# A change to a kernel

A Trainium2 kernel in Tile. Each change is traced through the code before it is run; then its result is given, and at the end why.

## The inputs

From the reference program:

~~~python
D_MODEL = 1024
BATCH = 1
SEQ = 512
DEPTH = 2
GRID_W = 64
CTX_LEN = 256
N_MIXERS = 3
N_RET = len(range(0, DEPTH, N_MIXERS))
N_HG = len(range(1, DEPTH, N_MIXERS))
N_M2 = len(range(2, DEPTH, N_MIXERS))
NORM_EPS = 1e-6
RET_HEADS = 4
RET_DK = D_MODEL // RET_HEADS
RET_DV = 2 * RET_DK
RET_PROJ = 2 * RET_HEADS * RET_DK + 2 * RET_HEADS * RET_DV
RET_CHUNK = 64
ROPE_BASE = 10000.0
HG_DK = 128
HG_HEADS = D_MODEL // HG_DK
HG_PROJ = 5 * D_MODEL
HG_CHUNK = 32
M2_DINNER = 2 * D_MODEL
M2_HEADDIM = 64
M2_HEADS = M2_DINNER // M2_HEADDIM
M2_GROUPS = 4
M2_HPG = M2_HEADS // M2_GROUPS
M2_DSTATE = 128
M2_CONV_DIM = M2_DINNER + 2 * M2_GROUPS * M2_DSTATE
M2_PROJ = M2_DINNER + M2_CONV_DIM + 2 * M2_HEADS
M2_CONV_W = 3
M2_CHUNK = 64
FFN_HIDDEN = 2816
FFN_CONV_W = 3
kernel_name = 'hybrid_ret_hgrn2_ssd_prefix_dit'
~~~

The reference program's inputs, by name, type and shape:

~~~text
x: float32 [1, 512, 1024]
c: float32 [1, 1024]
ctx: float32 [1, 256, 1024]
c_ctx: float32 [1024]
ada_w: float32 [2, 1024, 6144]
ada_b: float32 [2, 6144]
norm_g: float32 [2, 4, 1024]
ret_w_in: float32 [1, 1024, 6144]
ret_w_out: float32 [1, 2048, 1024]
ret_decay: float32 [1, 2, 4]
ret_gn: float32 [1, 2048]
hg_w_in: float32 [1, 1024, 5120]
hg_w_out: float32 [1, 1024, 1024]
hg_lb: float32 [2, 1024]
hg_gn: float32 [1, 1024]
m2_w_in: float32 [0, 1024, 5184]
m2_w_out: float32 [0, 2048, 1024]
m2_conv_w: float32 [0, 3, 3072]
m2_conv_b: float32 [0, 3072]
m2_dt_bias: float32 [0, 2, 32]
m2_a_log: float32 [0, 2, 32]
m2_d: float32 [0, 32]
m2_gn: float32 [0, 2048]
ffn_w_up: float32 [2, 1024, 5632]
ffn_conv_w: float32 [2, 3, 2816]
ffn_conv_b: float32 [2, 2816]
ffn_w_down: float32 [2, 2816, 1024]
~~~

## The kernel

This version passes the check below. Parts that the changes do not touch are left out, as marked.

~~~python
from collections import deque
from contextlib import ExitStack
import numpy as np
import concourse.bass as bass
import concourse.tile as tile
from concourse import mybir
F32 = mybir.dt.float32
F32R = mybir.dt.float32r
U8 = mybir.dt.uint8
AF = mybir.ActivationFunctionType
ALU = mybir.AluOpType
P = 128
D = 1024
NF = 8
TL = 512
TC = 256
T = TL + TC
W = 256
EPS = 1e-6
FT = 22
TINY = 1e-37
LAT = slice(0, TL)
CTX = slice(TL, T)
# ... lines 24 to 29 stand in the diff
        pool = lambda name, **kw: es.enter_context(tc.tile_pool(name=name, bufs=1, **kw))
        self.cp = pool("const")
        self.wp = pool("weights")
        self.up = pool("acts")
        self.dp = pool("scratch", space=bass.MemoryType.DRAM)
        self.pm = pool("psum", space=bass.MemoryType.PSUM)
    def acc(self, name, n=512):
        return self.pm.tile([P, 512], F32, tag="mm", name=name, bufs=6)[:, :n]
    def sml(self, name, n=512):
        return self.pm.tile([P, 512], F32, tag="sc", name=name, bufs=2)[:, :n]
    def const(self, name, dt=F32, pool=None, eng=None):
        ap = self.t[name]
        tl = (pool or self.cp).tile(list(ap.shape), dt, name="c_" + name)
        (eng or self.nc.scalar).dma_start(tl, ap)
        return tl
    def split(self, hi, lo, raw, eng=None):
        self.nc.scalar.activation(hi, raw, AF.Copy)
        (eng or self.nc.vector).tensor_tensor(lo, raw, hi.bitcast(F32), ALU.subtract)
    def wraw(self, srcs, kn, n, name):
        raw = self.wp.tile([P, kn, n], F32, tag="raw", name="r" + name, bufs=2)
        o = 0
        for s in srcs:
            self.nc.sync.dma_start(raw[:, :, o : o + s.shape[2]], s)
            o += s.shape[2]
        return raw
    def weights(self, srcs, kn, n, name, eng=None):
        raw = self.wraw(srcs if isinstance(srcs, list) else [srcs], kn, n, name)
        hi = self.wp.tile([P, kn, n], F32R, tag="hi", name="h" + name, bufs=2)
        lo = self.wp.tile([P, kn, n], F32R, tag="lo", name="l" + name, bufs=2)
        step = 1 if n == 512 else 2
        for k in range(0, kn, step):
            ks = slice(k, k + step)
            self.split(hi[:, ks], lo[:, ks], raw[:, ks], eng)
        return hi, lo
    def mm3g(self, outs, ks):
        nc = self.nc
        n = 3 * len(ks)
        for o, s in outs:
            i = 0
            for lh, ll, rh, rl in ks:
                for a, b in ((lh, rh), (lh, rl), (ll, rh)):
                    nc.tensor.matmul(o, a, b[:, s], start=(i == 0), stop=(i == n - 1))
                    i += 1
                yield 3 * o.shape[1]
    def mm3(self, outs, ks):
        for _ in self.mm3g(outs, ks):
            pass
# ... lines 77 to 85 stand in the diff
        return r
    def setup(self):
        nc, cp = self.nc, self.cp
        cT = self.const("cT", eng=nc.sync)
        self.fold, self.ada_b, self.norm_g, self.sel = (self.const(c) for c in ("fold", "ada_b", "norm_g", "sel"))
        self.rsel, self.ident = self.const("rsel"), self.const("ident")
        self.ones = cp.tile([P, P], F32, name="ones")
        nc.vector.memset(self.ones, 1.0)
        self.sc = cp.tile([P, NF, 32], F32, name="sc")
        nc.vector.memset(self.sc, 0.0)
        nc.scalar.activation(self.sc[:, :, 0:2], cT, AF.Silu)
        nc.vector.tensor_scalar(self.norm_g, self.norm_g, -0.5 / D, None, ALU.mult)
        self.mod = [cp.tile([P, 6, NF, 2], F32, name=f"mod{i}") for i in range(2)]
        self.rows = cp.tile([P, 2, 256], F32, name="rows")
        self.eps = cp.tile([P, 1], F32, name="eps")
        nc.vector.memset(self.eps, EPS)
        self.mv = {}
        self.gains = {k: self.dp.tile([2, D], F32, name=f"gain{k[0]}{k[1]}") for k in ((0, 2), (0, 5), (1, 2), (1, 5))}
        self.fill, self.acc_due, self.fin_due = deque(), None, None
    def small_params(self, tmp):
        nc, cp = self.nc, self.cp
        dec = self.const("ret_decay", eng=nc.sync)
        mk = lambda nm: cp.tile([P, 8], F32, name="lg_" + nm)
        x = tmp("lgs")
        nx, e, z, z2, s, w = (x[:, 8 * j : 8 * j + 8] for j in range(6))
        self.ret_lg, self.ret_nlg = mk("lg"), mk("nlg")
# ... lines 112 to 116 left out
        nc.vector.tensor_tensor(w, nx, w, ALU.subtract)
        nc.vector.scalar_tensor_tensor(e, w, 1.0, e, ALU.add, ALU.mult)
        nc.vector.tensor_scalar(w, e, 2.0, None, ALU.add)
# ... lines 120 to 134 left out
        mk = lambda nm: cp.tile([P, NF], F32, name="lb_" + nm)
# ... lines 136 to 147 left out
    def ada_mm(self, nm, raw, c):
        nc = self.nc
        rows = self.rows[:, c % 2]
        ps = self.sml("ada" + nm, 256)
# ... lines 152 to 164 left out
    def ada_now(self, i, s, c, big):
        nm = f"{i}_{s}_{c}"
        raw = big([P, NF, 256], F32, "rada" + nm)
# ... lines 168 to 170 left out
        rows = self.ada_mm(nm, raw, c)
# ... lines 172 to 178 left out
    def ada(self, i, s, spread=False):
        nc = self.nc
        scr = self.dp.tile([1 if spread else 4, 2, D], F32, name=f"ascr{i}_{s}")
        rows = self.rows
        load = lambda c: self.wraw([self.ada_src(i, s, c)], NF, 256, f"ada{i}_{s}_{c}")
        def part(c):
            rw = self.ada_mm(f"{i}_{s}_{c}", load(c), c)
            for v in range(2):
                nc.scalar.dma_start(scr[:, v, c * 256 : c * 256 + 256], rw[v:P:32, :])
# ... lines 188 to 235 left out
        ps = self.sml(f"adag{i}_{s}", P)[0:16]
# ... lines 237 to 246 left out
    def filler(self, n):
        for _ in range(n):
            if self.fill:
                self.fill.popleft()()
            elif self.acc_due:
                self.acc_due()
                self.acc_due = None
            elif self.fin_due:
                self.fin_due()
                self.fin_due = None
# ... lines 257 to 267 left out
        return self.up.tile(shape, dt, tag="u", name=name, bufs=4)
    def new_u(self, name):
        return [self.ubuf([P, 4, T], F32R, f"u{name}{j}") for j in range(4)]
    def uhl(self, u, k, s=ALL):
        return u[k // 4][:, k % 4, s], u[2 + k // 4][:, k % 4, s]
    def norm_in(self, nm, chunk, hsrc, mods, u, big, tmp, late):
        nc = self.nc
        t0, v = chunk
        cs = slice(t0, t0 + W)
        pair = lambda x, p: x[:, 2 * p : 2 * p + 2]
        hx = big([P, NF + 4, W], F32, "hc" + nm)
        yield "new"
        hc, sums = hx[:, :NF], hx[:, NF:]
        nc.sync.dma_start(hc, hsrc.rearrange("(f p) t -> p f t", p=P)[:, :, cs])
        yield "dma"
        for p in range(4):
            q = pair(sums, p // 2) if p % 2 == 0 else tmp(f"qh{p}{nm}").rearrange("p (a t) -> p a t", a=2)
            nc.scalar.activation(q, pair(hc, p), AF.Square)
            if p % 2:
                nc.vector.tensor_tensor(pair(sums, p // 2), pair(sums, p // 2), q, ALU.add)
        yield "sq_h"
        ps = self.sml(f"npsh{nm}", W)
        nc.vector.tensor_tensor(pair(sums, 0), pair(sums, 0), pair(sums, 1), ALU.add)
        self.colsum(ps, [sums[:, j] for j in range(2)])
        r = tmp(f"rh{nm}")
        rb = self.rstd(r[:, :W], r[:, W:], ps, D).unsqueeze(1).broadcast_to([P, 2, W])
        yield "norm_h"
        for p in range(4):
            (nc.gpsimd if p > 1 else nc.vector).tensor_tensor(pair(hc, p), pair(hc, p), rb, ALU.mult)
        yield "unit"
        A = mods()
        for p in range(4):
            uu = [pair(u[j + p // 2][:, :, cs], p % 2) for j in (0, 2)]
            for f in range(2):
                x, a = hc[:, 2 * p + f], A[:, 2 * p + f, v : v + 1]
                nc.scalar.activation(uu[0][:, f], x, AF.Copy, scale=a)
                nc.vector.scalar_tensor_tensor(uu[1][:, f], x, a, uu[0][:, f].bitcast(F32), ALU.mult, ALU.subtract)
            yield f"u{p}"
        for p in range(4):
            self.modulate(pair(hc, p), pair(A, p), pair(late(), p), v)
            self.split(*(pair(u[j + p // 2][:, :, cs], p % 2) for j in (0, 2)), pair(hc, p))
        yield "late"
    def handover(self, nm, y, hsrc, gain, mods, u, hdst, nb, big, tmp):
        nc = self.nc
        per = y[0].shape[1]
        hx = [big([P, 3, D], F32, f"hx{nm}{j}") for j in range((nb + 2) // 3)]
        if nb % 3:
# ... lines 315 to 365 stand in the diff
            for x in g:
                if x == label:
                    break
    def modulate(self, x, A, B, v):
        for f in range(2):
            self.nc.gpsimd.tensor_scalar(x[:, f], x[:, f], A[:, f, v : v + 1], B[:, f, v : v + 1], ALU.mult, ALU.add)
    def evac(self, y, b, c, ps, first):
        per = y[0].shape[1]
        dst = y[b // per][:, b % per, c * 512 : c * 512 + 512]
        if first:
            self.nc.scalar.activation(dst, ps, AF.Copy)
# ... lines 377 to 442 stand in the diff
        wi = self.t["ret_w_in"].rearrange("(k p) n -> p k n", p=P)
        A = [self.ada_now(0, 1, c, big) for c in range(4)]
        B = [self.ada_now(0, 0, c, big) for c in range(4)]
        h = [self.norm_in(f"in{ci}", ch, self.t["hT"], lambda: self.modvec(0, "A1"), u, big, tmp,
                          lambda: self.mod[0][:, 0]) for ci, ch in enumerate(BOTH)]
        def go(*gs):
            for g in gs:
                next(g, None)
        ws = [None, None]
        def lw(z):
            raw = self.wraw([wi[:, :, 1024 * z : 1024 * z + 256]], NF, 256, f"rl{z}")
            hi = self.wp.tile([P, NF, 256], F32R, tag="hi", name=f"hrl{z}", bufs=2)
            lo = self.wp.tile([P, NF, 256], F32R, tag="lo", name=f"lrl{z}", bufs=2)
            ws[z] = (hi, lo)
            yield
            for k in range(0, NF, 2):
                ks = slice(k, k + 2)
                self.split(hi[:, ks], lo[:, ks], raw[:, ks], None if z == 0 and k > 2 else nc.gpsimd)
                yield
        w0, w1 = lw(0), lw(1)
        to, (h0, h1, h2) = self.to, h
        go(*A)
        for g in h:
            to(g, "new")
        go(*B)
        with self.tc.manual_schedule(engines={mybir.EngineType.Activation}):
            go(A[0], A[0], A[1])
            to(h0, "dma")
            go(A[1], A[0])
            to(h0, "sq_h")
            go(A[1])
            to(h0, "norm_h", "unit")
            go(A[2], A[2], A[3], w0, A[3], A[2])
# ... lines 476 to 487 left out
        bs = self.mod[0][:, 0]
        bx = tmp("bx", 256).rearrange("p (k m) -> p k m", m=32)
        wb = [self.cp.tile([P, 2, 2], F32, name=f"wb{z}") for z in range(2)]
        def wbias(z):
            ps = self.sml(f"wb{z}", 256)
            for n, w in enumerate(ws[z]):
# ... lines 494 to 497 left out
            rows = self.rows[:, z]
            nc.scalar.activation(rows, ps, AF.Copy)
            yield
            pt = self.sml(f"wbt{z}", 4)
            for m in range(2):
                nc.tensor.matmul(pt[:, 2 * m : 2 * m + 2], rows[:, m * P : m * P + P], self.fold, start=True, stop=True)
# ... lines 504 to 506 left out
            yield
        wbs = [wbias(z) for z in range(2)]
        def split_b():
            nc.vector.memset(bx, 0.0)
            nc.vector.tensor_copy(bx[:, :, 0:2], bs)
        def each(ps):
            for j in range(4):
                epi(j, ps[j], wb[j // 2][:, j % 2])
        hooks = {
            (0, 1): lambda: to(h1, "norm_h", "unit"),
            (0, 2): lambda: (to(h1, "u3"), to(h2, "norm_h", "unit"), go(B[0])),
            (0, 3): lambda: (go(B[1], B[0]), extra()),
            (1, 0): lambda: (go(B[2], B[1]), to(h2, "u3")),
            (1, 1): lambda: go(B[3], B[2]),
            (1, 2): lambda: (go(B[3]), split_b(), to(h0, "late")),
            (1, 3): lambda: go(wbs[0]),
# ... lines 523 to 529 stand in the diff
        nc, t, tc = self.nc, self.t, self.tc
        wi = t["ret_w_in"].rearrange("(k p) n -> p k n", p=P)
        wo = t["ret_w_out"].rearrange("(k p) n -> p k n", p=P)
        es = ExitStack()
        rp = es.enter_context(tc.tile_pool(name="ret", bufs=1))
        big = lambda s, dt, n: rp.tile(s, dt, tag="b", name=n, bufs=7)
        tmp = lambda n, w=TL, dt=F32: rp.tile([P, TL], dt, tag="t", name=n, bufs=7)[:, :w]
        ogd = [self.dp.tile([P, 4, T], F32, name=f"ogd{h}") for h in range(3)]
        def strips(h):
            T1 = rp.tile([P, 896], F32, tag="T1", name=f"T1_{h}")
            T2 = rp.tile([P, 640], F32, tag="T2", name=f"T2_{h}")
            gf, ngb = self.ret_lg[:, h : h + 1], self.ret_nlg[:, 4 + h : 5 + h]
            def piece(dst, base, g, mask):
                w = dst.shape[1]
                nc.gpsimd.iota(dst, [[1, w]], base=base, channel_multiplier=-1, allow_small_or_imprecise_dtypes=True)
                nc.scalar.activation(dst, dst, AF.Exp, scale=g)
                if mask:
                    nc.gpsimd.affine_select(dst, dst, [[mask, w]], ALU.is_ge, 0.0, base=mask * base,
                                            channel_multiplier=-mask)
            for dst, n, bf, bb, m in ((T1, 448, -384, -384, 1), (T2, 320, 128, -640, 0)):
                for o in range(0, dst.shape[1], n):
                    s = slice(o, o + n)
                    tb = tmp(f"tb{h}{n}{o}", n)
                    piece(dst[:, s], o + bf, gf, m)
                    piece(tb, o + bb, ngb, -m)
                    nc.gpsimd.tensor_tensor(dst[:, s], dst[:, s], tb, ALU.add)
            return T1, T2
        def proj(col0, ncols, name, epi):
            for c in range(0, ncols, 256):
                wh, wl = self.weights(wi[:, :, col0 + c : col0 + c + 256], NF, 256, f"{name}{c}")
                for m in range(2):
                    pl, pc = self.acc(f"{name}l{c}{m}"), self.acc(f"{name}c{c}{m}", TC)
                    ms = slice(m * P, m * P + P)
                    self.mm3([(pl, LAT), (pc, CTX)],
# ... lines 564 to 567 left out
        def rot(X, h, which, j, pl, wb=None):
# ... lines 569 to 580 left out
        def flat(X, h, which, j, pc, wb=None):
# ... lines 582 to 590 left out
        def qk(h):
            X = [big([P, 2, 2, T], F32R, f"qk{which}_{h}") for which in range(2)]
# ... lines 593 to 595 left out
            for which in range(2):
                proj(which * 1024 + h * 256, 256, f"qk{which}_{h}_",
                     lambda j, pl, pc, which=which: epi(which, j, pl, pc))
            return X
        def vproj(h):
            vh, vl = big([P, 6, 512], F32R, f"vh{h}"), big([P, 6, 512], F32R, f"vl{h}")
            c0 = 2048 + h * 512
            ws = [self.weights(wi[:, 4 * c : 4 * c + 4, c0 : c0 + 512], 4, 512, f"v{h}_{c}", None if h or c else nc.gpsimd)
                  for c in range(2)]
            def mm(ps, s, c):
                ss = slice(s * P, s * P + P)
                for k in range(4):
                    uh, ul = self.uhl(u, 4 * c + k, ss)
                    wh, wl = ws[c][0][:, k], ws[c][1][:, k]
# ... lines 610 to 612 left out
            def tok(s, ps=None):
# ... lines 614 to 618 left out
                sm = rp.tile([P, 2], F32, tag="vs", name=f"vs{h}_{s}", bufs=2)
# ... lines 620 to 624 left out
            pss = [self.acc(f"v{h}_{s}") for s in range(2)] if h == 0 else [None] * 2
# ... lines 626 to 632 left out
        def attend(h, q, k, v, T1, T2):
# ... lines 634 to 673 left out
            def squares(ts, width):
                sq = [tmp(f"sq{h}{width}{d}", width) for d in range(4)]
# ... lines 676 to 688 left out
            def step(i):
# ... lines 690 to 696 left out
        def gate(h, on):
            og = [big([P, 4, T], F32R, f"og{j}_{h}") for j in range(2)] if h == 3 else None
            late = []
            def epi(m, pl, pc):
# ... lines 701 to 705 left out
                def rest():
                    for sg, s in sgs:
                        nc.vector.scalar_tensor_tensor(on[:, m, s], sg, self.ret_gn[:, h * 4 + m : h * 4 + m + 1],
                                                       on[:, m, s], ALU.mult, ALU.mult)
                    if og:
                        self.split(og[0][:, m], og[1][:, m], on[:, m])
# ... lines 712 to 722 left out
        with tc.manual_schedule(engines={mybir.EngineType.SP}):
# ... lines 724 to 729 left out
            def part(j, ps, wb):
                (rot if ps.shape[1] == TL else flat)(X0, 0, j // 2, j % 2, ps, wb)
# ... lines 732 to 735 left out
        st = strips(0)
        q, k = X0
        v = vproj(0)
        for h in range(4):
            on = attend(h, q, k, v, *st)
            if h < 3:
                st = strips(h + 1)
# ... lines 743 to 751 left out
        for h in range(3):
            alloc = self.ubuf if h < 2 else big
            ogs.append([alloc([P, 4, T], F32R, f"ogr{j}_{h}") for j in range(2)])
            for k in range(4):
                self.split(ogs[h][0][:, k], ogs[h][1][:, k], ogf[h][:, k])
        ogs.append(og)
        y = [big([P, 3, D], F32, f"yr{j}") for j in range(2)]
        for c in range(2):
            outs = [self.acc(f"wo{c}{b}") for b in range(6)]
            for h in range(3):
                wh, wl = self.weights(wo[:, 4 * h : 4 * h + 4, c * 512 : c * 512 + 512], 4, 512, f"wo{c}{h}")
                for b, ps in enumerate(outs):
                    for k in range(4):
                        xh, xl = (ogs[h][z][:, k, b * P : b * P + P] for z in range(2))
                        for z, (l, r) in enumerate(((xh, wh), (xh, wl), (xl, wh))):
                            nc.tensor.matmul(ps, l, r[:, k], start=(h == 0 and k == 0 and z == 0),
                                             stop=(h == 2 and k == 3 and z == 2))
                    if h == 2:
                        self.evac(y, b, c, ps, True)
                self.filler(1 + (h == 1))
        self.ada_end()
        w = [self.weights(wo[:, 12:16, c * 512 : c * 512 + 512], 4, 512, f"wot{c}") for c in range(2)]
        outs = self.tail(w, lambda k: (og[0][:, k], og[1][:, k]), y, 6, lambda nb: mk(nb, y, big, tmp), nxt)
        es.close()
# ... lines 776 to 784 stand in the diff
        wd = t["ffn_w_down"][i].rearrange("(k p) n -> p k n", p=P)
        both = nb == 6
        width = T if both else TL
        toks = [LAT, CTX] if both else [LAT]
        es = ExitStack()
        fp = es.enter_context(self.tc.tile_pool(name=f"ffn{i}", bufs=1))
        cw, cb = self.const("conv_w", pool=fp), self.const("conv_b", pool=fp)
        big = lambda s, dt, n: fp.tile(s, dt, tag="b", name=n, bufs=7)
        banks = lambda: [(self.acc(f"f{self.uid()}", s.stop - s.start), s) for s in toks]
        def conv(mt, pa):
            c = fp.tile([P, T], F32, tag="c", name=f"c{i}{mt}", bufs=4)
            w = lambda j: cw[:, i, j, mt : mt + 1]
            for ps, s in pa:
                nc.scalar.activation(c[:, s], ps, AF.Identity, bias=cb[:, i, mt : mt + 1], scale=w(1))
                L = 64 if s is LAT else TC
                c3 = c[:, s].rearrange("p (r l) -> p r l", l=L)
                p3 = ps.rearrange("p (r l) -> p r l", l=L)
                nc.vector.scalar_tensor_tensor(c3[:, :, 1:], p3[:, :, : L - 1], w(0), c3[:, :, 1:],
                                               ALU.mult, ALU.add)
                nc.vector.scalar_tensor_tensor(c3[:, :, : L - 1], p3[:, :, 1:], w(2), c3[:, :, : L - 1],
                                               ALU.mult, ALU.add)
            nc.scalar.activation(c[:, :width], c[:, :width], AF.Gelu_apprx_tanh)
            return c
        def gated(c, pv, hi, lo):
            for ps, s in pv:
                nc.vector.tensor_tensor(c[:, s], ps, c[:, s], ALU.mult)
            self.split(hi, lo, c[:, :width])
        tmp = lambda n: fp.tile([P, T], F32, tag="c", name=n, bufs=4)[:, :TL]
        sizes = (6, 6, 6, 4)
        gts, y = [], []
        def gview(k, part):
            gt = gts[part]
            if k >= 4 and len(gt) == 2:
                gt.append(big([P, 4, T], F32R, f"gt{i}{part}2"))
            v = lambda hl: (gt[hl][:, k] if k < 4 else gt[2][:, hl * 2 + k - 4])[:, :width]
            return v(0), v(1)
        def down(part):
# ... lines 822 to 824 left out
            for c in range(2):
                outs = [self.acc(f"f{self.uid()}") for _ in range(nb)]
                for k1 in range(0, nt, 3):
                    wh, wl = self.weights(wd[:, k0 + k1 : k0 + k1 + 3, c * 512 : c * 512 + 512], 3, 512,
                                          f"d{i}{part}{c}{k1}")
                    for b, ps in enumerate(outs):
                        for k in range(3):
                            xh, xl = (z[:, b * P : b * P + P] for z in gview(k1 + k, part))
                            for z, (l, r) in enumerate(((xh, wh), (xh, wl), (xl, wh))):
                                nc.tensor.matmul(ps, l, r[:, k], start=(k1 + k == 0 and z == 0),
                                                 stop=(k1 + k == nt - 1 and z == 2))
                        if k1 + 3 == nt:
                            self.evac(y, b, c, ps, part == 0)
                self.filler(1)
        unit = 0
        for part, nt in enumerate(sizes):
            gts.append([big([P, 4, T], F32R, f"gt{i}{part}{j}") for j in range(2)])
            for pr in range(nt // 2):
# ... lines 843 to 846 left out
                else:
                    wa = self.weights(wu[:, :, m0 * P : m0 * P + 256], NF, 256, f"ua{i}_{m0}")
                    wv = self.weights(wu[:, :, FT * P + m0 * P : FT * P + m0 * P + 256], NF, 256, f"uv{i}_{m0}")
                    for m in range(2):
                        ms = slice(m * P, m * P + P)
                        pa, pv = banks(), banks()
                        self.mm3(pa, [(wa[0][:, k, ms], wa[1][:, k, ms], *self.uhl(u, k)) for k in range(NF)])
                        c = conv(m0 + m, pa)
                        self.mm3(pv, [(wv[0][:, k, ms], wv[1][:, k, ms], *self.uhl(u, k)) for k in range(NF)])
                        gated(c, pv, *gview(2 * pr + m, part))
                        self.filler(1)
                unit += 1
                if part and pr == 0:
                    down(part - 1)
        if nxt is None:
            self.ada_end()
        w = [self.weights(wd[:, FT - 4 : FT, c * 512 : c * 512 + 512], 4, 512, f"dt{i}{c}") for c in range(2)]
        outs = self.tail(w, lambda k: gview(k, 3), y, nb, lambda nb: mk(nb, y, big, tmp), nxt)
# ... lines 865 to 875 stand in the diff
        wo = t["hg_w_out"].rearrange("(k p) n -> p k n", p=P)
        es = ExitStack()
        hp = es.enter_context(tc.tile_pool(name="hgrn", bufs=1))
        ies = ExitStack()
        ip = ies.enter_context(tc.tile_pool(name="heads", bufs=1))
        tl = lambda shape, tag, name, bufs: ip.tile(shape, F32, tag=tag, name=name, bufs=bufs)
        tmp = lambda n, w=TL: hp.tile([P, TL], F32, tag="t", name=n, bufs=8)[:, :w]
        mf = tl([P, 7, P], "L", "mf", 3)
        nc.scalar.dma_start(mf, t["masks"])
        masks = hp.tile([P, 7, P], U8, name="masks")
        nc.vector.tensor_copy(masks, mf)
        ident = self.ident
        half = lambda n: hp.tile([P, 4, TL], F32, tag="og", name=n, bufs=2)
        og = [half(f"hog{j}") for j in range(2)]
# ... lines 890 to 892 left out
        def vpart(h, ss):
            if not ss[0]:
                vs[h] = (self.weights(wi[:, :, 3072 + P * h : 3072 + P * h + 256], NF, 256, f"hv{h}"), [])
            (wh, wl), out = vs[h]
            for s in ss:
                ps = self.acc(f"hv{h}{s}", 256)
                yield from self.mm3g([(ps, ALL)], [(*self.uhl(u, k, slice(s * P, s * P + P)), wh[:, k], wl[:, k])
                                                   for k in range(NF)])
                out.append(tl([P, 256], "v", f"hv{h}{s}", 9))
                nc.scalar.activation(out[-1], ps, AF.Copy)
        def project(h, z, outs=None, between=()):
            AK = hp.tile([P, 2, 2, T], F32, tag="AK", name=f"AK{h}", bufs=2)
            A, K = AK[:, 0], AK[:, 1]
            oml, lb = self.oml[:, h : h + 1], self.lb[:, h : h + 1]
            z.update(A=A, K=K)
            done = 0
            for j, k in ((1, 2), (0, 4)):
# ... lines 910 to 916 stand in the diff
                    else:
                        ms = slice(m * P, m * P + P)
                        o = [(self.acc(f"hp{self.uid()}"), LAT)]
                        if j:
                            o.append((self.acc(f"hp{self.uid()}", TC), CTX))
                        yield from self.mm3g(o, [(wh[:, k_, ms], wl[:, k_, ms], *self.uhl(u, k_)) for k_ in range(NF)])
                    done += 1
                    if j:
                        for ps, s in o:
                            nc.scalar.activation(A[:, m, s], ps, AF.Sigmoid)
                            nc.scalar.activation(K[:, m, s], ps, AF.Sigmoid, scale=-1.0)
                        nc.gpsimd.tensor_scalar(A[:, m], A[:, m], oml, lb, ALU.mult, ALU.add)
                    else:
                        s, ps = tmp(f"qg{h}{m}"), o[0][0]
# ... lines 931 to 936 left out
        def attend(h, z):
            A, K, q, g = z["A"], z["K"], z["q"], z["g"]
            v = lambda n: vs[h - h % 2][1][n][:, (h % 2) * P : (h % 2) * P + P]
            k0 = tmp(f"k0{h}")
            nc.gpsimd.tensor_tensor(k0, K[:, 0, LAT], K[:, 1, LAT], ALU.add)
            Q = tl([P, 2, TL], "Q", f"Q{h}", 2)
            nc.vector.tensor_tensor(Q[:, 0], q, A[:, 0, LAT], ALU.mult)
            nc.gpsimd.tensor_tensor(Q[:, 1], q, A[:, 1, LAT], ALU.mult)
            tots, cur = [A], A
            for li in range(7):
                n = T >> (li + 1)
                nt = tl([P, 2, n], f"T{li}", f"T{li}_{h}", 1 if li < 6 else 2)
                pr = cur.rearrange("p d (n l) -> p d n l", l=2)
                nc.gpsimd.tensor_tensor(nt, pr[:, :, :, 0], pr[:, :, :, 1], ALU.mult)
# ... lines 951 to 954 left out
            for n in range(4):
                for b in range(2):
                    rows = slice(64 * b, 64 * b + 64)
# ... lines 958 to 960 left out
            for b in range(2):
                rows = slice(64 * b, 64 * b + 64)
                nc.vector.tensor_tensor(DG[rows, :, rows], n4(ps)[rows, :, rows],
                                        ident[rows, rows].unsqueeze(1).broadcast_to([64, 4, 64]), ALU.mult)
            for li in range(7):
# ... lines 966 to 974 left out
                for X, d, hd in ((K, 0, 0), (K, 1, 1), (Q, 0, 1), (Q, 1, 0)):
                    nb = X.shape[2] // (2 * hh)
# ... lines 977 to 981 left out
                for n in range(4):
                    for b in range(2):
                        rows, cols = (slice(64 * z, 64 * z + 64) for z in (b, b ^ x))
                        nc.tensor.matmul(ck(ps, n)[rows, cols], ck(L[:, 0], n)[:, rows], ck(L[:, 1], n)[:, cols],
                                         start=True, stop=True, tile_position=(0, 64 * b))
                for b in range(2):
                    rows, cols = (slice(64 * z, 64 * z + 64) for z in (b, b ^ x))
# ... lines 989 to 992 left out
            order = ((4, 5, 0, 1, 2, 3), (5, 4, 3, 2, 1, 0))
# ... lines 994 to 1002 left out
            for d in range(2):
                st = tl([P, P], "s0", f"s0{h}{d}", 2)
# ... lines 1005 to 1067 left out
        for _ in chain(project(0, z, outs0), vpart(0, range(3))):
# ... lines 1069 to 1086 left out
        outs = self.tail(w, lambda k: (gh[1][:, k], gh[3][:, k]), y, 4, lambda nb: mk(nb, y, big, tmp), nxt, 1)
        es.close()
        return outs
    def run(self):
        with self.tc.manual_schedule(engines={mybir.EngineType.PE}):
            self.body()
# ... lines 1093 to 1101 left out
            def mk(nb, y, big, tmp):
                mods = lambda: (self.modvec(nxt[0], nxt[1]), self.mod[nxt[0]][:, nxt[2]])
                return self.handover(nm, y, hsrc, gain, mods, None if nxt is None else u(), hdst, nb, big, tmp)
# ... lines 1105 to 1110 left out
        outs = self.retention(u0, mk1, (lambda: self.ffn_lead(0), u1))
# ... lines 1112 to 1114 left out
        outs = self.ffn(0, outs, u1(), 6, mk2, (self.hgrn_lead, u2))
        self.ada(1, 5)
        outs = self.hgrn(outs, u2(), mk3, (lambda: self.ffn_lead(1), u3))
# ... lines 1118 to 1123 left out
        cs = np.stack([np.cos(ang.astype(np.float64)), np.sin(ang.astype(np.float64)) * sgn], 1)
# ... lines 1125 to 1181 left out
~~~

## The check

Each version is built for the chip and then run in the instruction-level simulator with its race detector on. The run must end, and the outputs must be finite and agree with the reference within bounds. A version can fail by a data race, a semaphore race, a deadlock, NaN or inf, wrong values, a read of memory that it has not written, or a refusal by the build. The simulator fills memory that was never written with NaN and refuses most reads of bytes that still belong to an earlier tile. Tile gives a tile its slot at its first write; tiles of one tag take their slots in the order in which the code first writes them, while other ready work may be reordered; a deadlock over slots is found when the kernel is built. The race detector takes semaphore waits and drains, with what follows from them, as order. Queue order serves between TensorE's matmuls and transposes, except in the row-tile case below; on another engine it does not order a compute instruction's write after an earlier compute instruction's read, whatever the distance. It also counts as data races, when nothing orders them, two engines on one PSUM bank and 32-partition quadrant, reads included; two matmuls from different row tiles of one tiling mode into one bank and quadrant; and two Pool instructions in which different Q7 cores both read or both write the same 16 partitions, the cores being counted from each operand's start partition. A wait on an engine's compute instruction covers its earlier compute instructions. Most reads of SBUF or PSUM bytes last written under another tensor's name are refused, padding included.

## Change 1, to the kernel above

~~~diff
--- before.py
+++ after.py
@@ -24,6 +24,35 @@
 ALL = slice(None)
 BOTH = [(0, 0), (256, 0), (512, 1)]
 LATENT = BOTH[:2]
+class Step:
+    def __init__(self, eng, cost, deps, rank, emit, slack):
+        self.eng, self.cost, self.deps, self.rank, self.emit, self.slack = eng, cost, deps, rank, emit, slack
+        self.end = None
+class Plan:
+    def __init__(self):
+        self.steps = []
+    def add(self, eng, cost, deps, rank, emit, slack=0.0):
+        self.steps.append(Step(eng, cost, list(deps), rank, emit, slack))
+        return self.steps[-1]
+    def run(self):
+        free = {"PE": 0.0, "ACT": 0.0, "DVE": 0.0, "SP": 0.0}
+        left = list(self.steps)
+        now = 0.0
+        while left:
+            ready = lambda s: max([d.end + 0.1 + s.slack for d in s.deps], default=0.0)
+            known = [s for s in left if all(d.end is not None for d in s.deps)]
+            for eng in free:
+                can = [s for s in known if s.eng == eng and ready(s) <= now and free[eng] <= now]
+                if can:
+                    s = min(can, key=lambda s: s.rank)
+                    s.emit()
+                    s.end = free[eng] = now + s.cost
+                    left.remove(s)
+                    known.remove(s)
+            known = [s for s in left if all(d.end is not None for d in s.deps)]
+            nxt = [max(ready(s), free[s.eng]) for s in known]
+            if left:
+                now = max(now, min(nxt))
 class Net:
     def __init__(self, es, tc, t):
         self.tc, self.nc, self.t = tc, tc.nc, t
@@ -77,9 +106,13 @@
     def colsum(self, out, parts):
         for j, a in enumerate(parts):
             self.nc.tensor.matmul(out, self.ones, a, start=(j == 0), stop=(j == len(parts) - 1))
+    def newton(self, r, ssum):
+        self.refine(r[:, 0:1], r[:, 1:2], ssum, D)
     def rstd(self, r, w, ssum, n):
+        self.nc.scalar.activation(r, ssum, AF.Abs_reciprocal_sqrt, bias=self.eps, scale=1.0 / n)
+        return self.refine(r, w, ssum, n)
+    def refine(self, r, w, ssum, n):
         nc = self.nc
-        nc.scalar.activation(r, ssum, AF.Abs_reciprocal_sqrt, bias=self.eps, scale=1.0 / n)
         nc.vector.tensor_tensor(w, r, r, ALU.mult)
         nc.vector.scalar_tensor_tensor(w, ssum, n * EPS, w, ALU.add, ALU.mult)
         nc.vector.scalar_tensor_tensor(r, w, -3.0 * n, r, ALU.add, ALU.mult)
@@ -315,51 +348,90 @@
             g = hx[-1][:, 2:3]
         else:
             g = big([P, 3, D], F32, "gr" + nm)[:, 0:2]
-        small = lambda n, w: self.cp.tile([P, w], F32, tag=f"sm{w}", name=f"{n}{nm}", bufs=6)
-        def load():
-            rows = hsrc.rearrange("(b p) d -> p b d", p=P)
-            for j, x in enumerate(hx):
-                n = min(3, nb - 3 * j)
-                nc.sync.dma_start(x[:, :n], rows[:, 3 * j : 3 * j + n])
-            for v in range(g.shape[1]):
-                nc.scalar.dma_start(g[:, v], self.gains[gain][v : v + 1].broadcast_to([P, D]))
-        def block(b):
-            ts, v = slice(b * P, b * P + P), int(b >= 4)
-            yb, hb = y[b // per][:, b % per], hx[b // 3][:, b % 3]
-            ss = small(f"ss{b}", 4)
-            r = small(f"r{b}", 2)
+        small = lambda n, w: self.cp.tile([P, w], F32, tag=f"sm{w}", name=f"{n}{nm}", bufs=12)
+        rows = hsrc.rearrange("(b p) d -> p b d", p=P)
+        for j, x in enumerate(hx):
+            n = min(3, nb - 3 * j)
+            nc.sync.dma_start(x[:, :n], rows[:, 3 * j : 3 * j + n])
+        for v in range(g.shape[1]):
+            nc.scalar.dma_start(g[:, v], self.gains[gain][v : v + 1].broadcast_to([P, D]))
+        yb = lambda b: y[b // per][:, b % per]
+        hb = lambda b: hx[b // 3][:, b % 3]
+        if u is not None:
+            A, B = mods()
+        def norms(b, tails):
+            ts, v, pr = slice(b * P, b * P + P), int(b >= 4), b // 2
+            ss, r, q, dg = {}, {}, {}, {}
+            add = self.plan.add
+            half = lambda c: slice(c * 512, c * 512 + 512)
+            def evac(c):
+                if not c:
+                    ss[0] = small(f"ss{b}", 4)
+                nc.vector.tensor_tensor(yb(b)[:, half(c)], tails[c].ps, yb(b)[:, half(c)], ALU.add)
+            def square(c):
+                nc.scalar.activation(tmp(f"sq{nm}{b}{c}"), yb(b)[:, half(c)], AF.Square, accum_out=ss[0][:, c : c + 1])
+            def start(d, x):
+                d[0] = small(f"{'rq'[d is q]}{b}", 2)
+                nc.scalar.activation(d[0][:, 0:1], x, AF.Abs_reciprocal_sqrt, bias=self.eps, scale=1.0 / D)
+            sq = []
             for c in range(2):
-                cs = slice(c * 512, c * 512 + 512)
-                ps = yield
-                nc.vector.tensor_tensor(yb[:, cs], ps, yb[:, cs], ALU.add)
-                nc.scalar.activation(tmp(f"sq{nm}{b}{c}"), yb[:, cs], AF.Square, accum_out=ss[:, c : c + 1])
-            nc.vector.tensor_tensor(ss[:, 2:3], ss[:, 0:1], ss[:, 1:2], ALU.add)
-            ry = self.rstd(r[:, 0:1], r[:, 1:2], ss[:, 2:3], D)
-            nc.vector.scalar_tensor_tensor(yb, yb, ry, g[:, v], ALU.mult, ALU.mult)
-            nc.vector.tensor_tensor(hb, hb, yb, ALU.add)
+                e = add("DVE", 0.67, [tails[c]], (pr, 0), lambda c=c: evac(c))
+                tails[c].freed = e
+                sq.append(add("ACT", 0.75, [e], (pr, 1), lambda c=c: square(c)))
+            n = add("DVE", 0.16, sq, (-1,), lambda: nc.vector.tensor_tensor(ss[0][:, 2:3], ss[0][:, 0:1], ss[0][:, 1:2],
+                                                                            ALU.add))
+            n = add("ACT", 0.28, [n], (-1,), lambda: start(r, ss[0][:, 2:3]))
+            n = add("DVE", 0.55, [n], (-1,), lambda: self.newton(r[0], ss[0][:, 2:3]))
             if u is None:
-                nc.sync.dma_start(hdst[ts], hb)
-                yield "end"
-                return
-            nc.gpsimd.dma_start(hdst[ts], hb)
-            nc.scalar.activation(yb, hb, AF.Square, accum_out=ss[:, 3:4])
-            r2 = small(f"q{b}", 2)
-            rh = self.rstd(r2[:, 0:1], r2[:, 1:2], ss[:, 3:4], D)
-            nc.scalar.activation(yb, hb, AF.Copy, scale=rh)
-            yield "z"
-            A, B = mods()
-            z = yb.rearrange("p (f c) -> p f c", c=P)
-            for j in range(2):
-                ps = self.sml(f"tr{nm}{b}{j}")
-                for f in range(4):
-                    nc.tensor.transpose(ps[:, f * P : f * P + P], z[:, 4 * j + f], self.ident)
-                for f in range(4):
-                    k = 4 * j + f
-                    nc.scalar.activation(z[:, k], ps[:, f * P : f * P + P], AF.Identity,
-                                         scale=A[:, k, v : v + 1], bias=B[:, k, v : v + 1])
-                self.split(u[j][:, :, ts], u[2 + j][:, :, ts], z[:, 4 * j : 4 * j + 4])
-            yield "u"
-        return load, [block(b) for b in range(nb)]
+                for c in range(2):
+                    cs = half(c)
+                    n = add("DVE", 1.35, [n], (pr, 2), lambda cs=cs: (
+                        nc.vector.scalar_tensor_tensor(yb(b)[:, cs], yb(b)[:, cs], r[0][:, 0:1], g[:, v, cs],
+                                                       ALU.mult, ALU.mult),
+                        nc.vector.tensor_tensor(hb(b)[:, cs], hb(b)[:, cs], yb(b)[:, cs], ALU.add),
+                        (nc.sync, nc.scalar)[c].dma_start(hdst[ts, cs], hb(b)[:, cs])))
+                return None
+            n = add("DVE", 1.28, [n], (pr, 2), lambda: nc.vector.scalar_tensor_tensor(
+                yb(b), yb(b), r[0][:, 0:1], g[:, v], ALU.mult, ALU.mult))
+            n = add("DVE", 1.23, [n], (pr, 2), lambda: (
+                nc.vector.tensor_tensor(hb(b), hb(b), yb(b), ALU.add), nc.gpsimd.dma_start(hdst[ts], hb(b))))
+            n = add("ACT", 1.23, [n], (pr, 3), lambda: nc.scalar.activation(yb(b), hb(b), AF.Square,
+                                                                           accum_out=ss[0][:, 3:4]))
+            n = add("ACT", 0.28, [n], (-1,), lambda: start(q, ss[0][:, 3:4]))
+            n = add("DVE", 0.55, [n], (-1,), lambda: self.newton(q[0], ss[0][:, 3:4]))
+            def diag():
+                dg[0] = self.cp.tile([P, P], F32, tag="diag", name=f"dg{nm}{b}", bufs=4)
+                nc.vector.tensor_scalar(dg[0], self.ident, q[0][:, 0:1], None, ALU.mult)
+            n = add("DVE", 0.25, [n], (-1,), diag)
+            return n, dg
+        def turn(pr, ready):
+            add, v, cs = self.plan.add, int(pr == 2), slice(pr * W, pr * W + W)
+            done = []
+            for j in range(4):
+                ps = {}
+                def cross(j=j, ps=ps):
+                    ps[0] = self.sml(f"tr{nm}{pr}{j}").rearrange("p (f t) -> p f t", f=2)
+                    for f in range(2):
+                        for z, (_, dg) in enumerate(ready):
+                            k = 2 * j + f
+                            nc.tensor.matmul(ps[0][:, f, z * P : z * P + P], hb(2 * pr + z)[:, k * P : k * P + P], dg[0],
+                                             start=True, stop=True)
+                x = yb(2 * pr + j // 2).rearrange("p (f t) -> p f t", f=4)[:, j % 2 * 2 : j % 2 * 2 + 2]
+                hi, lo = (u[z + j // 2][:, j % 2 * 2 : j % 2 * 2 + 2, cs] for z in (0, 2))
+                def mod(j=j, ps=ps, x=x):
+                    for f in range(2):
+                        k = 2 * j + f
+                        nc.scalar.activation(x[:, f], ps[0][:, f], AF.Identity, scale=A[:, k, v : v + 1],
+                                             bias=B[:, k, v : v + 1])
+                prev = self.cross[-2:][:1] if len(self.cross) > 1 else []
+                t = add("PE", 0.45, [n for n, _ in ready] + prev, (0,), cross, 1.0)
+                m = add("ACT", 0.95, [t], (pr, 4), mod)
+                self.cross.append(m)
+                e = add("ACT", 0.62, [m], (pr, 5), lambda hi=hi, x=x: nc.scalar.activation(hi, x, AF.Copy))
+                done.append(add("DVE", 0.67, [e], (pr, 6), lambda hi=hi, lo=lo, x=x: nc.vector.tensor_tensor(
+                    lo, x, hi.bitcast(F32), ALU.subtract)))
+            return done
+        return norms, turn
     @staticmethod
     def to(g, *labels):
         for label in labels:
@@ -377,66 +449,100 @@
         else:
             self.nc.vector.tensor_tensor(dst, ps, dst, ALU.add)
     def tail(self, w, x, y, nb, mk, nxt, mid=None):
-        load, gens = mk(nb)
-        load()
-        for g in gens:
-            next(g)
-        def part(b, c, kr, ps):
+        self.plan, self.cross = Plan(), []
+        add = self.plan.add
+        norms, turn = mk(nb)
+        def part(step, b, c, kr):
+            if step.ps is None:
+                step.ps = self.acc(f"tl{self.uid()}")
             for k in kr:
                 xh, xl = (z[:, b * P : b * P + P] for z in x(k))
                 for z, (l, r) in enumerate(((xh, w[c][0]), (xh, w[c][1]), (xl, w[c][0]))):
-                    self.nc.tensor.matmul(ps, l, r[:, k], start=(k == 0 and z == 0), stop=(k == 3 and z == 2))
-            if kr[-1] == 3:
-                gens[b].send(ps)
+                    self.nc.tensor.matmul(step.ps, l, r[:, k], start=(k == 0 and z == 0), stop=(k == 3 and z == 2))
         order = [(b, c) for b in range(nb - 2) for c in range(2)] + [(nb - 2 + b, c) for c in range(2) for b in range(2)]
         n0 = 2 if mid is None else 4
-        pss = [self.acc(f"tl{self.uid()}") for _ in range(n0)]
-        for e, ps in zip(order, pss):
-            part(*e, range(3), ps)
-        if mid is not None:
-            self.filler(mid)
-        for e, ps in zip(order, pss):
-            part(*e, range(3, 4), ps)
-        done = 0
-        for n, (b, c) in enumerate(order[n0:], n0):
-            part(b, c, range(4), self.acc(f"tl{self.uid()}"))
-            if nxt and n >= 6 and n % 2 == 0 and done < nb - 3:
-                next(gens[done])
-                done += 1
-        if not nxt:
-            return None
-        load, ctx = nxt[0]()
-        ws = [z() for z in load]
-        turn = lambda b: lambda: next(gens[b])
-        if nb == 6:
-            hooks = {(0, 0): turn(3), (0, 2): turn(4), (1, 0): turn(5)}
-        else:
-            turn(1)()
-            hooks = {(0, 0): turn(2), (0, 1): turn(3)}
-        return self.lead(ws, ctx, nxt[1](), BOTH if nb == 6 else LATENT, hooks)
+        parts = []
+        def begin(st, b, c, kr):
+            st.emit = lambda: part(st, b, c, kr)
+        for n, (b, c) in enumerate(order):
+            st = add("PE", 2.73 if n >= n0 else 2.05, [], (1, n + (n >= n0) * 20), None)
+            st.ps = None
+            begin(st, b, c, range(4) if n >= n0 else range(3))
+            parts.append(st)
+        before = [] if mid is None else [add("PE", 0.5, [], (1, 18), lambda: self.filler(mid))]
+        last = list(parts)
+        for n, (b, c) in enumerate(order[:n0]):
+            st = add("PE", 0.68, [parts[n]], (1, 19, n), None)
+            def rest(n=n, b=b, c=c):
+                part(parts[n], b, c, range(3, 4))
+                last[n].ps = parts[n].ps
+            st.emit = rest
+            last[n] = st
+        by = {e: last[n] for n, e in enumerate(order)}
+        ready = [norms(b, [by[b, c] for c in range(2)]) for b in range(nb)]
+        for n in range(6, len(order)):
+            parts[n].deps.append(last[n - 6].freed)
+        outs = None
+        if nxt:
+            outs = self.lead(*nxt[0](), nxt[1](), BOTH if nb == 6 else LATENT,
+                             [turn(p, ready[2 * p : 2 * p + 2]) for p in range(nb // 2)],
+                             [by[nb - 1, c] for c in range(2)], [p.freed for p in last[-6:]], before)
+        with self.tc.manual_schedule(engines={mybir.EngineType.Activation, mybir.EngineType.DVE}):
+            self.plan.run()
+        return outs and outs()
     def uid(self):
         self.n_uid = getattr(self, "n_uid", 0) + 1
         return self.n_uid
-    def lead(self, ws, ctx, u, chunks, hooks):
-        pl = [self.acc(f"ld{self.uid()}") for _ in range(4)]
-        pc = [None] * 4
-        self.lead_ps = pl, pc
-        for z in range(2):
-            if ctx[z]:
-                bank = self.acc(f"ld{self.uid()}")
-                pc[2 * z], pc[2 * z + 1] = bank[:, :TC], bank[:, TC : 2 * TC]
+    def lead(self, specs, ctx, u, chunks, us, freed, banks, before):
+        add, nc = self.plan.add, self.nc
+        wt, need, pl, pc = [], [], [], [None] * 4
+        for z, (srcs, name) in enumerate(specs):
+            raw, hl = [], []
+            got = add("SP", 0.1, before, (0,), lambda raw=raw, srcs=srcs, name=name: raw.append(
+                self.wraw(srcs, NF, 256, name)))
+            wt.append(hl)
+            need.append([])
+            for k in range(0, NF, 2):
+                ks = slice(k, k + 2)
+                def hi(ks=ks, raw=raw, hl=hl, name=name):
+                    if not hl:
+                        hl.extend(self.wp.tile([P, NF, 256], F32R, tag=t, name=t[0] + name, bufs=2) for t in ("hi", "lo"))
+                    nc.scalar.activation(hl[0][:, ks], raw[0][:, ks], AF.Copy)
+                e = add("ACT", 0.6, [freed[z], got], (-1 if z == 0 else 1, 9), hi)
+                need[z].append(add("DVE", 0.67, [e], (-1 if z == 0 else 1, 9), lambda ks=ks, raw=raw, hl=hl: (
+                    nc.vector.tensor_tensor(hl[1][:, ks], raw[0][:, ks], hl[0][:, ks].bitcast(F32), ALU.subtract))))
+        def piece(ci, t0, v, j):
+            if not pl:
+                pl.extend(self.acc(f"ld{self.uid()}") for _ in range(4))
+                for z in range(2):
+                    if ctx[z]:
+                        bank = self.acc(f"ld{self.uid()}")
+                        pc[2 * z], pc[2 * z + 1] = bank[:, :TC], bank[:, TC : 2 * TC]
+            wh, wl = wt[j // 2]
+            ms = slice(j % 2 * P, j % 2 * P + P)
+            self.mm3([(pc[j] if v else pl[j][:, t0 : t0 + W], slice(t0, t0 + W))],
+                     [(wh[:, k, ms], wl[:, k, ms], *self.uhl(u, k)) for k in range(NF)])
         for ci, (t0, v) in enumerate(chunks):
             for j in range(4):
-                if v and pc[j] is None:
-                    continue
+                if not v or ctx[j // 2]:
+                    add("PE", 2.88, us[ci] + need[j // 2] + banks[:4], (2, ci, j), lambda ci=ci, t0=t0, v=v, j=j:
+                        piece(ci, t0, v, j), 0.2)
+        return lambda: [[(pl[j], LAT)] + ([(pc[j], CTX)] if pc[j] is not None else []) for j in range(4)]
+    def lead_in(self, ws, u, hooks):
+        pl = [self.acc(f"ld{self.uid()}") for _ in range(4)]
+        pc = []
+        for z in range(2):
+            bank = self.acc(f"ld{self.uid()}")
+            pc += [bank[:, :TC], bank[:, TC : 2 * TC]]
+        self.lead_ps = pl, pc
+        for ci, (t0, v) in enumerate(BOTH):
+            for j in range(4):
                 wh, wl = ws[j // 2]
                 ms = slice(j % 2 * P, j % 2 * P + P)
                 o = pc[j] if v else pl[j][:, t0 : t0 + W]
-                cs = slice(t0, t0 + W)
-                self.mm3([(o, cs)], [(wh[:, k, ms], wl[:, k, ms], *self.uhl(u, k)) for k in range(NF)])
+                self.mm3([(o, slice(t0, t0 + W))], [(wh[:, k, ms], wl[:, k, ms], *self.uhl(u, k)) for k in range(NF)])
                 if (ci, j) in hooks:
                     hooks[ci, j]()
-        return [[(pl[j], LAT)] + ([(pc[j], CTX)] if pc[j] is not None else []) for j in range(4)]
     def first(self, u, big, tmp, extra, epi):
         nc = self.nc
         pair = lambda x, p: x[:, 2 * p : 2 * p + 2]
@@ -523,7 +629,7 @@
             (2, 0): lambda: (go(wbs[1], wbs[0]), to(h1, "late")),
             (2, 1): lambda: (go(wbs[1]), each(self.lead_ps[0])),
         }
-        self.lead(ws, (True, True), u, BOTH, hooks)
+        self.lead_in(ws, u, hooks)
         each(self.lead_ps[1])
         to(h2, "late")
     def retention(self, u, mk, nxt):
@@ -776,9 +882,7 @@
         return outs
     def ffn_lead(self, i):
         wu = self.t["ffn_w_up"][i].rearrange("(k p) n -> p k n", p=P)
-        def load(c):
-            return self.weights(wu[:, :, c : c + 256], NF, 256, f"fl{i}{c}", None if c else self.nc.gpsimd)
-        return [lambda: load(0), lambda: load(FT * P)], (i == 0, i == 0)
+        return [([wu[:, :, c : c + 256]], f"fl{i}{c}") for c in (0, FT * P)], (i == 0, i == 0)
     def ffn(self, i, outs0, u, nb, mk, nxt):
         nc, t = self.nc, self.t
         wu = t["ffn_w_up"][i].rearrange("(k p) n -> p k n", p=P)
@@ -865,11 +969,10 @@
         es.close()
         return outs
     def hgrn_lead(self):
-        return [lambda: self.hgrn_w(0, 1, 2, self.nc.gpsimd), lambda: self.hgrn_w(0, 0, 4)], (True, False)
-    def hgrn_w(self, h, j, k, eng=None):
+        return [(self.hgrn_src(0, *jk), f"hl{jk[0]}") for jk in ((1, 2), (0, 4))], (True, False)
+    def hgrn_src(self, h, *cols):
         wi = self.t["hg_w_in"].rearrange("(k p) n -> p k n", p=P)
-        col = lambda j: wi[:, :, 1024 * j + P * h : 1024 * j + P * h + P]
-        return self.weights([col(j), col(k)], NF, 256, f"hw{h}{j}{k}", eng)
+        return [wi[:, :, 1024 * j + P * h : 1024 * j + P * h + P] for j in cols]
     def hgrn(self, outs0, u, mk, nxt):
         nc, t, tc = self.nc, self.t, self.tc
         wi = t["hg_w_in"].rearrange("(k p) n -> p k n", p=P)
@@ -910,7 +1013,7 @@
                 if not j:
                     yield from between
                 if not outs:
-                    wh, wl = self.hgrn_w(h, j, k)
+                    wh, wl = self.weights(self.hgrn_src(h, j, k), NF, 256, f"hw{h}{j}{k}")
                 for m in range(2):
                     if outs:
                         o = outs[done]
~~~

### Trace

1. The hunks, in order.
 - `Step`/`Plan`: pure Python list scheduling over PE, ACT, DVE and SP. Emission order becomes program order.
 - `newton`, `rstd`, `refine`: `rstd` is split into its ACT start and its DVE refinement.
 - `handover`: `sm2`/`sm4` go from 6 to 12 slots; new tag `diag` (4 × [P,128] F32); `norms` per block and `turn` per pair; transposes become matmuls into `sc` banks; `mods()` is called early.
 - `tail`, `lead`: planned steps touching the `mm` tag (6), `raw`/`hi`/`lo` (2 each), under a manual schedule of ACT and DVE.
 - `lead_in`: the old `lead`, for `first` only.
 - `ffn_lead`, `hgrn_lead`, `hgrn_src`: return sources and names in place of loaded weights.

2. Can `Plan.run` stop or raise? `min(nxt)` needs a non-empty `known`, so the graph must be acyclic. Part n≥6 depends on `last[n - 6].freed`; that evacuation depends only on part n-6. Lead pieces depend on `us`, `need` and `banks`, and nothing depends on a piece. `now` takes exactly the value later compared by `ready(s) <= now`, so no rounding gap arises. Ranks are integer tuples, and `min` never compares the steps. Closed.

3. Is `.freed` set, and `.ps` known, on the right objects? `norms` sets `tails[c].freed = e`, where `tails` are members of `last`, before the loop `for n in range(6, len(order))`. For n<n0, `part(parts[n], ...)` keeps the bank and `last[n].ps = parts[n].ps` passes it on. `evac(0)` makes `ss[0]`; part (b,0) always precedes (b,1), and equal ranks resolve by list order. Closed.

4. PSUM `mm`, nb=6: n=0..5 take six banks; n=6 waits for evacuation 0, and n=11 for evacuation 5. `banks[:4]` are the evacuations of n=6..9, so `pl[0..3]` have four banks. The `pc` banks are first written for chunk 2, whose `us[2]` needs blocks 4 and 5, hence evacuations 10 and 11. For nb=4, parts 6 and 7 reuse the banks of 0 and 1, and `pl` those of 2..5. Could a piece overtake parts 10 and 11? Its rank is 2 against theirs of 1, and evacuations 4 and 5 are ready long before. The two column halves of one `pl` bank are complete groups in sequence, so the second `start` clears bits, not data, as the Trainium skill's PSUM page states.

5. PSUM `sc`, two banks: `prev = self.cross[-2:][:1]` makes cross j wait for the `mod` two earlier. The `filler` step has rank (1,18) and comes before the `rest` steps, so its bank is requested ahead of every cross. Cross j on PE and `mod` j-1 on ACT use different banks. Closed.

6. Is the transpose by matmul right? `lhsT` is `hb` as [token, feature] and `rhs` is the diagonal of the refined factor, so the output is feature by token, scaled per token. The Trainium skill's TensorE page gives `lhsT.T @ rhs`. Both operands are F32 in SBUF, and the output is 128 columns in one bank; four outputs fill 512. k=2j+f maps to `u[j // 2]` row `j % 2 * 2 + f`, agreeing with `uhl`. The factor's scale is unchanged, since `newton` reaches the same `refine` as the former `rstd`.

7. Who still needs `yb` when `mod` writes it through `x`? Cross depends on both blocks' `diag`, which follows the second Square; from there the data lives in `hb`. j=0,1 use block 2pr's row, j=2,3 the other, 256 columns each, with no overlap. The tile is fully written. Closed.

8. `diag` has four slots. Block 4 needs the diagonal of block 0 released by cross (0, j=3). Could DVE stop there while PE waits for a later DVE evacuation? Block 4 ends at part 10, near 28 units, and its diagonal comes several units later. Block 1 ends near 11, and pair 0's crosses, with top rank, finish near 29. They are emitted first. `sm2` takes at most 12 tiles per tail, `sm4` six.

9. Weight slots: `hi` for z=0 waits for `by[nb-1, 0]`, the last user of `w[0]` in `order`; z=1 waits for `by[nb-1, 1]`, the last user of `w[1]`. The `raw` loads follow the filler when `mid` is given, so its raw tile comes first. `need[z]` covers all four k pairs before a piece. Names such as `hfl00` and `lfl00` differ.

10. `u` slots in the hgrn tail: `gh` may sit in the `u` slots (lines left out). Then a `hi` copy can block ACT until the last tail matmul. Does PE stand behind ACT there? For pair 0, the first `mod` ends near t+1.5, then the second near t+2.45 (rank 4 beats 5), then the copy is emitted. Crosses 2 and 3 need only those two mods, already ahead of the copy. Parts 6 and 7 need evacuations 0 and 1, long past. Pair 1 follows all parts. No cycle appears even in that case.

11. `mods()` now precedes `filler(mid)`. Does that filler write the modulation? The printed line before hgrn is `self.ada(1, 5)`, which serves `gains[(1, 5)]`, not the shift or scale of the next norm. Retention runs `ada_end` before its tail; ffn(0) passes no `mid`, so no filler runs there. The body of `ada` is left out in part; nothing printed shows an unwritten read.

12. Space: growth is 4×512 = 2048 bytes for `diag` and about 12 small slots, roughly 2.4 KiB per partition. Retention looks tightest: weights 49152, `u` 49152, `b` 86016, `t` 14336, T1 3584, T2 2560, in all 204800. Printed constants (`ones`, `ident`, `sc`, `rows`, `mod`) are near 4.9 KB. `diag` and the small tiles come on top, and so do constants whose shapes are not printed. The total cannot be formed, so a refusal stays possible.

13. Final block: halves of `yb` and `hb` are stored from `nc.sync` and `nc.scalar` to disjoint columns, after the add. `outs and outs()` gives None with no next phase. `first` uses `lead_in` and `self.lead_ps`, still set there.

14. Weighed: plan order, bank counts, weight slots and indices close. The riskiest new access is the `hi` copy into fresh `u` slots amid crosses; rank (pr,4) ahead of (pr,5), with the dependency `prev`, closes it. What remains is the space margin in step 12, not shown to be crossed, with a slot deadlock behind it. The forecast is a pass.

Verdict before the run: it passes the check (chance of passing: 70 in 100).

### Result

The version passed the check. It also gave the right result on a Trainium2 chip.

## Why change 1 passed

A near version deadlocked:

~~~text
DeadlockException: Deadlock detected!
Tile rada1_5_2_15416 (needed by I-15417, InstDMACopy from kernel.py::81) is waiting for a slot of tag 'raw' of pool 'weights' (bufs=2); all of that tag's slots are held by rfl10_15370, rfl12816_15372.
If the tiles on a line above must be live at the same time, raise bufs= for their tag or give some of them another tag.
  line 1281, in kernel: with tile.TileContext(nc, schedule_with_timeline_sim=True) as tc:
~~~

From that version to this one:

~~~diff
--- before.py
+++ after.py
@@ -36,5 +36,5 @@
         return self.steps[-1]
     def run(self):
-        free = {"PE": 0.0, "ACT": 0.0, "DVE": 0.0}
+        free = {"PE": 0.0, "ACT": 0.0, "DVE": 0.0, "SP": 0.0}
         left = list(self.steps)
         now = 0.0
@@ -470,6 +470,5 @@
             begin(st, b, c, range(4) if n >= n0 else range(3))
             parts.append(st)
-        if mid is not None:
-            add("PE", 0.5, [], (1, 18), lambda: self.filler(mid))
+        before = [] if mid is None else [add("PE", 0.5, [], (1, 18), lambda: self.filler(mid))]
         last = list(parts)
         for n, (b, c) in enumerate(order[:n0]):
@@ -488,5 +487,5 @@
             outs = self.lead(*nxt[0](), nxt[1](), BOTH if nb == 6 else LATENT,
                              [turn(p, ready[2 * p : 2 * p + 2]) for p in range(nb // 2)],
-                             [by[nb - 1, c] for c in range(2)], [p.freed for p in last[-6:]])
+                             [by[nb - 1, c] for c in range(2)], [p.freed for p in last[-6:]], before)
         with self.tc.manual_schedule(engines={mybir.EngineType.Activation, mybir.EngineType.DVE}):
             self.plan.run()
@@ -495,10 +494,11 @@
         self.n_uid = getattr(self, "n_uid", 0) + 1
         return self.n_uid
-    def lead(self, specs, ctx, u, chunks, us, freed, banks):
+    def lead(self, specs, ctx, u, chunks, us, freed, banks, before):
         add, nc = self.plan.add, self.nc
         wt, need, pl, pc = [], [], [], [None] * 4
         for z, (srcs, name) in enumerate(specs):
-            raw = self.wraw(srcs, NF, 256, name)
-            hl = []
+            raw, hl = [], []
+            got = add("SP", 0.1, before, (0,), lambda raw=raw, srcs=srcs, name=name: raw.append(
+                self.wraw(srcs, NF, 256, name)))
             wt.append(hl)
             need.append([])
@@ -508,8 +508,8 @@
                     if not hl:
                         hl.extend(self.wp.tile([P, NF, 256], F32R, tag=t, name=t[0] + name, bufs=2) for t in ("hi", "lo"))
-                    nc.scalar.activation(hl[0][:, ks], raw[:, ks], AF.Copy)
-                e = add("ACT", 0.6, [freed[z]], (-1 if z == 0 else 1, 9), hi)
+                    nc.scalar.activation(hl[0][:, ks], raw[0][:, ks], AF.Copy)
+                e = add("ACT", 0.6, [freed[z], got], (-1 if z == 0 else 1, 9), hi)
                 need[z].append(add("DVE", 0.67, [e], (-1 if z == 0 else 1, 9), lambda ks=ks, raw=raw, hl=hl: (
-                    nc.vector.tensor_tensor(hl[1][:, ks], raw[:, ks], hl[0][:, ks].bitcast(F32), ALU.subtract))))
+                    nc.vector.tensor_tensor(hl[1][:, ks], raw[0][:, ks], hl[0][:, ks].bitcast(F32), ALU.subtract))))
         def piece(ci, t0, v, j):
             if not pl:
~~~

The easiest place to break is the two-slot `raw` tag in the hgrn tail. There `filler(mid)`, with `mid` of 1, emits one pending step of `ada(1, 5)`, which loads its own `raw` tile and multiplies from it on PE. The next phase's two weight loads want the same two slots.

Those tiles are freed only after `hi` and the subtraction. Both lie behind `freed[z]`, which is `by[nb - 1, c]`, the last user of `w[c]`. PE has a manual order, with the filler at rank (1, 18), ahead of the `rest` steps and the later parts.

The near version called `raw = self.wraw(srcs, NF, 256, name)` while `lead` was being built, before `self.plan.run()` emitted the filler. So `rfl10` and `rfl12816` took both slots, as the message says, and `rada1_5_2` had none. The filler waits for a slot, PE stops at the filler, the last tail parts never run, and the two tiles are never released.

Here `got = add("SP", 0.1, before, (0,), ...)` depends on the filler step, so `rada1_5_2` is first written earlier. `"SP"` in `free` lets that step be emitted at all, and `e` waits on `[freed[z], got]`. The deciding rule is the code's slot count with Tile's order of first writes; the message confirms it.

The trace in hindsight. Step 9 decided it: "The `raw` loads follow the filler when `mid` is given". It did not trace the cycle through `freed[z]`, and the last step ranked the `u` copies as riskier.

Step 7 is false: "256 columns each". Each `x` takes two of four 256-column groups, so 512 columns; the halves still do not overlap.

Step 8 is false: "near 28 units". Two parts of 2.05, two of 0.68 and nine of 2.73 give 30.03 before any cross, which only widens the margin.

Step 13 is false in saying that halves of `yb` are stored: the code stores only `hb(b)[:, cs]`, and `yb` goes into it through the add. The two stores still go to disjoint columns.

Step 12's space doubt and step 8's slot doubt are settled by the build. Steps 10 and 11 leaned on left-out lines, `gh` and the body of `ada`; the pass settles that no failure came from them in the check.

To carry over. When a change prefetches the next phase's tiles in a tag that deferred work still uses, check that the deferred work's tile is written first if releasing the prefetched tiles depends on engine work queued behind it. Follow the release back to the last matmul that frees the destination slots.
